# A change to a kernel

A Trainium2 kernel in raw Bass. Each change is traced through the code before it is run; then its result is given, and at the end why.

## The inputs

From the reference program:

~~~python
D_MODEL = 1024
BATCH = 1
SEQ = 1024
DEPTH = 1
PLE_DIM = 256
D_POOL = D_MODEL // 2
POOL_WINDOWS = (2, 4, 8, 16)
N_POOL_GROUPS = len(POOL_WINDOWS)
POOL_GROUP_DIM = D_POOL // N_POOL_GROUPS
SB_HEADS = 8
SB_HEAD_DIM = 64
D_SB = SB_HEADS * SB_HEAD_DIM
Q_BLOCK = 128
D_FF = ((8 * D_MODEL // 3 + 255) // 256) * 256
D_IN = D_POOL + 3 * D_SB + 2 * D_MODEL
RMS_EPS = 1e-6
A_HEADS = 8
A_HEAD_DIM = 64
A_WIDTH = A_HEADS * A_HEAD_DIM
DECAY_LORA = 64
ICLR_LORA = 64
DECAY_SCALE = 0.6065306597
GN_EPS = 64e-5
B_HEADS = 8
QK_NOPE_DIM = 64
QK_ROPE_DIM = 32
V_HEAD_DIM = 64
Q_LORA_RANK = 256
KV_LORA_RANK = 128
B_WIDTH = B_HEADS * V_HEAD_DIM
ROPE_THETA = 10000.0
NORM_EPS = 1e-6
N_BRANCHES = 2
SHIFT_COLS = 3 * A_WIDTH + DECAY_LORA + ICLR_LORA
IN_COLS = SHIFT_COLS + A_WIDTH + Q_LORA_RANK + KV_LORA_RANK + QK_ROPE_DIM + B_WIDTH + N_BRANCHES * D_MODEL
_drawn_inputs = setup_inputs
def setup_inputs(seed=0):
    out = dict(first_inputs(seed))
    for name, value in second_inputs(seed + 1).items():
        if name != "x":
            out[name + "_2"] = value
    return out
def setup_inputs(seed=0):
    import zlib
    import numpy as np
    out = dict(_drawn_inputs(seed))
    spreads = {}
    factors = {'pool_scale': 3.754,
     'norm_ple': 8.0,
     'b_gate_2': 8.0,
     'k_k_2': 48.2,
     'gn_bias_2': 57.728,
     'g_q_2': 8.0,
     'g_kv_2': 7.702,
     'w0_2': 3.371,
     'w_decay_up_2': 6.325,
     'w_iclr_up_2': 2.88,
     'k_a_2': 8.0,
     'gn_gain_2': 8.0}
    for name, (base, spread) in spreads.items():
        noise = np.random.default_rng([zlib.crc32(name.encode()), seed]).standard_normal(out[name].shape)
        drawn = base * np.exp(spread * noise) if base else spread * noise
        out[name] = __import__('jax').numpy.asarray(drawn.astype(out[name].dtype))
    for name, factor in factors.items():
        out[name] = (out[name] * factor).astype(out[name].dtype)
    return out
~~~

## The kernel

This version passes the check below. Parts that the changes do not touch are left out, as marked.

~~~python
from contextlib import ExitStack
import numpy as np
import concourse.bass as bass
from concourse import mybir
F32 = mybir.dt.float32
F32R = mybir.dt.float32r
I32 = mybir.dt.int32
ACT = mybir.ActivationFunctionType
ALU = mybir.AluOpType
AX = mybir.AxisListType
P = 128
D = 1024
S = 1024
# ... lines 14 to 20 stand in the diff
PAIRS = 4
HD = 64
FF = 2816
FF_TILES = FF // P
# ... lines 25 to 28 left out
CH = 64
NC = HALF // CH
LEVELS = 5
ROPE = 32
# ... lines 33 to 46 left out
N_CONST = _at
# ... lines 48 to 55 left out
BLK = {"pool": 0}
TILE = {"pool": 0}
def _stage(name, after, blocks, tiles):
    BLK[name] = BLK[after] + blocks
    TILE[name] = TILE[after] + tiles
# ... lines 61 to 74 left out
    def sem(self, name):
        if name not in self.sems:
            self.sems[name] = self.ctx.enter_context(self.nc.semaphore(name))
        return self.sems[name]
    def at(self, name, offset, shape, dt=F32):
        return self.nc.alloc_sbuf_tensor_at(name, [P, *shape], dt, offset=offset)
def layout(nc, ctx):
    k = Core(nc, ctx)
    kb = 1024
    W = 16512
    K = W + 24 * kb
    H = K + 10 * kb
    X = H + 64 * kb
# ... lines 88 to 92 left out
    k.const = k.at("const", K, [N_CONST])
    k.vec = k.at("vec", V + 12 * kb, [N_VEC])
    k.one = k.at("one", V + 12 * kb + 4 * N_VEC, [1])
    k.h_hi = k.at("h_hi", H, [KT, S], F32R)
    k.h_lo = k.at("h_lo", H + 32 * kb, [KT, S], F32R)
    k.x = k.at("x_res", X, [KT, S])
    k.inv = k.at("inv", V, [S])
# ... lines 100 to 112 left out
    k.u_pad = k.at("u_pad", X, [16 + S])
    k.win = [k.at(f"win{n}", X + (n + 1) * 4160, [16 + S]) for n in range(2)]
    k.pooled = k.at("pooled", X + 3 * 4160, [S])
    k.ya_hi = k.at("ya_hi", C, [4, S], F32R)
    k.ya_lo = k.at("ya_lo", C + 16 * kb, [4, S], F32R)
    k.yb_hi = k.at("yb_hi", C + 32 * kb, [4, S], F32R)
    k.yb_lo = k.at("yb_lo", C + 48 * kb, [4, S], F32R)
# ... lines 120 to 127 stand in the diff
    k.merged = k.at("merged", X, [KT, S])
    k.x_again = k.at("x_again", C, [KT, S])
    k.hid_hi = k.at("hid_hi", C, [SUB, S], F32R)
    k.hid_lo = k.at("hid_lo", C + 32 * kb, [SUB, S], F32R)
# ... lines 132 to 134 left out
    k.cq_hi = k.at("cq_hi", X, [2, S], F32R)
    k.cq_lo = k.at("cq_lo", X + 8 * kb, [2, S], F32R)
# ... lines 137 to 147 left out
    k.mla_vt = k.at("mla_vt", V + 4 * kb, [S])
    k.mla_out = k.at("mla_out", C + 32 * kb, [4, S])
    k.mla_pt = k.at("mla_pt", V + 8 * kb, [2, HALF])
    k.latent = k.at("latent", C + 32 * kb, [3, S])
    k.latent_sq = k.at("latent_sq", C + 44 * kb, [3, S])
    k.latent_std = k.at("latent_std", C + 56 * kb, [2, S])
    k.pos = k.at("pos", V + 4 * kb, [S], I32)
    k.angle = k.at("angle", V + 8 * kb, [S])
    k.turns = k.at("turns", X + 16 * kb, [S])
# ... lines 157 to 164 stand in the diff
    at = X + 3 * 4128
    k.rw_z = k.at("rw_z", at, [S])
    k.rw_sg = k.at("rw_sg", at + 4 * kb, [S])
    k.rw_b = k.at("rw_b", at + 8 * kb, [S])
    k.rw_kk = k.at("rw_kk", at + 12 * kb, [S])
    k.rw_centred = k.at("rw_centred", at + 16 * kb, [HALF])
# ... lines 171 to 182 left out
    at = C + 12 * kb
# ... lines 184 to 192 left out
    k.back = [k.at(f"back{n}", at, [S]) for n, at in enumerate([X + 4 * n * kb for n in (0, 1, 2, 5, 6)] + [C, C + 4 * kb])]
# ... lines 194 to 196 left out
    k.dps = nc.alloc_psum_tensor("dps", [P, 2, S], F32)
    k.aps = nc.alloc_psum_tensor("aps", [P, 4, HALF], F32)
    return k
def const(k, name, lo=0, hi=P):
    a, b = CONST[name]
    return k.const[lo:hi, a:b]
def vec(k, name, n):
    return k.vec[:, bass.ds(n + VEC[name], 1)] if not isinstance(n, int) else k.vec[:, VEC[name] + n:VEC[name] + n + 1]
def one(t, n):
    return t[:, n, :] if isinstance(n, int) else t[:, bass.ds(n, 1), :].rearrange("p a t -> p (a t)")
def dense(k, pe, blk, slot, sub, rhs_hi, rhs_lo, n_k, pair, use, done, rows=P, ready=None,
          first=True, last=True, freed=None):
    pe.wait_ge(k.sem("w_split"), blk + 1)
    if first:
        pe.wait_ge(k.sem(f"pair{pair}_out"), use + 1)
    for t in range(n_k):
        if ready is not None:
            pe.wait_ge(k.sem(ready[0]), ready[1] + t + 1)
        for n, (w, x) in enumerate(((k.w_hi, rhs_hi), (k.w_hi, rhs_lo), (k.w_lo, rhs_hi))):
            for h in range(2):
                mm = k.nc.tensor.matmul(k.dps[0:rows, pair, h * HALF:(h + 1) * HALF], w[:, slot, sub + t, 0:rows],
                                        x(t)[:, h * HALF:(h + 1) * HALF],
                                        start=first and t == 0 and n == 0, stop=last and t == n_k - 1 and n == 2)
        if freed is not None and t < n_k - 1:
            mm.then_inc(k.sem(freed), 1)
    if done is not None:
        mm.then_inc(k.sem(done), 1)
# ... lines 224 to 230 left out
        mm = k.nc.tensor.matmul(k.dps[:, pair, h * HALF:(h + 1) * HALF], w[:, slot, t, :], x[:, t, h * HALF:(h + 1) * HALF],
                                start=n < 2, stop=n >= 6 * KT - 2, skip_group_check=True)
# ... lines 233 to 237 left out
        mm = k.nc.tensor.matmul(k.aps[:, h, :], const(k, "mean"), k.sumsq[:, h * HALF:(h + 1) * HALF],
                                start=True, stop=True)
    mm.then_inc(k.sem("stat_done"), 1)
def fixed_wait(k, act):
    act.wait_ge(k.sem("vec_loaded"), 16)
def gain_of(k, gain, n):
    return k.gain_next[:, n:n + 1] if gain == "next" else vec(k, gain, n)
def split_act(k, act, n, gain=None, src=None):
    src = k.x if src is None else src
    scale = 1.0 if gain is None else gain_of(k, gain, n)
    if not isinstance(n, int):
        fixed_wait(k, act)
    k.nc.scalar.activation(one(k.h_hi, n), one(src, n), ACT.Copy, scale=scale).then_inc(k.sem("h_hi_done"), 1)
def split_dve(k, dve, fill, n, gain=None, src=None):
    src = k.x if src is None else src
    dve.wait_ge(k.sem("h_hi_done"), n + (KT * fill + 1))
    if gain is None:
        ins = k.nc.vector.tensor_tensor(one(k.h_lo, n), one(src, n), one(k.h_hi, n).bitcast(F32), ALU.subtract)
    else:
        ins = k.nc.vector.scalar_tensor_tensor(one(k.h_lo, n), one(src, n), gain_of(k, gain, n),
                                               one(k.h_hi, n).bitcast(F32), ALU.mult, ALU.subtract)
    ins.then_inc(k.sem("h_lo_done"), 1)
def square_wait(k, act, norm, n):
    act.wait_ge(k.sem("sumsq_done"), n + (KT * norm + 1))
def square_act(k, act, norm, n, sq, waited=False):
    if not waited:
        square_wait(k, act, norm, n)
    if not isinstance(n, int) and not waited:
        fixed_wait(k, act)
    k.nc.scalar.activation(sq, one(k.x, n), ACT.Square).then_inc(k.sem("sq_done"), 1)
# ... lines 268 to 272 left out
def sumsq_dve(k, dve, norm, n, sq):
    dve.wait_ge(k.sem("sumsq_done"), n + (KT * norm + 2))
    dve.wait_ge(k.sem("sq_done"), n + (KT * norm + 1))
    k.nc.vector.tensor_tensor(k.sumsq[:, :], k.sumsq[:, :], sq, ALU.add).then_inc(k.sem("sumsq_done"), 1)
# ... lines 277 to 280 left out
def inv_dve(k, dve, norm):
    dve.wait_ge(k.sem("std_done"), norm + 1)
    k.nc.vector.reciprocal(k.inv[:, :], k.std[:, :]).then_inc(k.sem("inv_done"), 1)
    dve.wait_ge(k.sem("inv_done"), norm + 1)
def rows(x):
    return lambda t: x[:, t, :]
def entry_act(k, act, x_t):
    for q in range(4):
        act.dma_start(k.x[:, 2 * q:2 * q + 2, :], x_t[:, 2 * q:2 * q + 2, :]).then_inc(k.sem(f"x_loaded{q}"), 16)
    act.wait_ge(k.sem("vec_loaded"), 16)
    for n in range(KT):
        if n % 2 == 0:
            act.wait_ge(k.sem(f"x_loaded{n // 2}"), 16)
# ... lines 294 to 299 stand in the diff
    for n in range(KT):
        split_dve(k, dve, 0, n, "norm_mix")
        sumsq_dve(k, dve, 0, n, k.sq[n % 2][:, :])
    inv_dve(k, dve, 0)
def pool_pe(k, pe):
    for g in range(POOL_GROUPS):
        dense(k, pe, BLK["pool"] + g, g % 2, 0, rows(k.h_hi), rows(k.h_lo), KT, g % 2, g // 2, "blk_done",
              ready=("h_lo_done", 0) if g == 0 else None)
        if g == 0:
            pe.wait_ge(k.sem("const_loaded"), 16)
            stat(k, pe, 0)
def pool_dve(k, dve):
    v = k.nc.vector
    dve.wait_ge(k.sem("const_loaded"), 16)
    v.memset(k.u_pad[:, 0:16], 0.0).then_inc(k.sem("u_zero"), 1)
    sums = 0
    for g, w in enumerate(WINDOWS):
        dve.wait_ge(k.sem("blk_done"), BLK["pool"] + g + 1)
# ... lines 318 to 320 left out
        v.tensor_tensor(k.u_pad[:, 16:], k.dps[:, g % 2, :], k.inv[:, :], ALU.mult).then_inc(k.sem(f"pair{g % 2}_out"), 1)
        dve.wait_ge(k.sem(f"pair{g % 2}_out"), g // 2 + 2)
        src, reach, step = k.u_pad, 1, 1
        while step < w:
            dst = k.win[0] if src is not k.win[0] else k.win[1]
            v.tensor_tensor(dst[:, reach:], src[:, reach:], src[:, reach - step:16 + S - step],
                            ALU.add).then_inc(k.sem("win_done"), 1)
# ... lines 328 to 334 left out
        v.tensor_tensor(k.pooled[:, 0:16], src[:, 16:32], k.const[:, a:a + 16], ALU.mult).then_inc(k.sem("head_done"), 1)
        v.scalar_tensor_tensor(k.pooled[:, 16:], src[:, 32:], 1.0 / w, k.u_pad[:, 32:], ALU.mult,
                               ALU.subtract).then_inc(k.sem("body_done"), 1)
        dve.wait_ge(k.sem("head_done"), g + 1)
        v.tensor_tensor(k.pooled[:, 0:16], k.pooled[:, 0:16], k.u_pad[:, 16:32], ALU.subtract).then_inc(k.sem("pooled_done"), 1)
        dve.wait_ge(k.sem("pool_hi_done"), g + 1)
        v.tensor_tensor(k.ya_lo[:, g, :], k.pooled[:, :], k.ya_hi[:, g, :].bitcast(F32),
                        ALU.subtract).then_inc(k.sem("pool_lo_done"), 1)
def pool_act(k, act):
    for g in range(POOL_GROUPS):
        act.wait_ge(k.sem("body_done"), g + 1)
        act.wait_ge(k.sem("pooled_done"), g + 1)
# ... lines 347 to 424 stand in the diff
    v.memset(k.sb_q[0][HD:P, :], 0.0)
# ... lines 426 to 496 stand in the diff
        for g in range(2):
            dense(k, pe, blk + g, (j + g) % 2, 0, rows(k.h_hi), rows(k.h_lo), KT, g, use[g], "blk_done")
    def branches(i, j):
        blk, use = i * 6 + (blk0 + 3 * j), [i * 4 + (use0[g] + 2 * j) for g in range(2)]
        dense(k, pe, blk + 2, j, 0, rows(k.ya_hi), rows(k.ya_lo), 4, 0, use[0] + 1, "branch_a_done")
        dense(k, pe, blk + 2, j, 4, rows(k.yb_hi), rows(k.yb_lo), 4, 1, use[1] + 1, "blk_done")
    if ready is None:
# ... lines 504 to 513 left out
def merge_dve(k, dve, blk0, use0):
    v = k.nc.vector
    def gates(i, j):
        blk = i * 6 + (blk0 + 3 * j)
        for g in range(2):
            dve.wait_ge(k.sem("blk_done"), blk + (g + 1))
            v.tensor_tensor(k.tmp[g][:, :], k.dps[:, g, :], k.inv[:, :], ALU.mult).then_inc(k.sem(f"pair{g}_out"), 1)
    def branches(i, j):
        n, blk, use = i * 2 + j, i * 6 + (blk0 + 3 * j), [i * 4 + (use0[g] + 2 * j) for g in range(2)]
        dve.wait_ge(k.sem("branch_a_done"), i * 2 + (j + 1))
        dve.wait_ge(k.sem("gate_done"), i * 4 + (2 * j + 1))
        v.tensor_tensor(one(k.merged, n), k.dps[:, 0, :], k.tmp0[:, :], ALU.mult).then_inc(k.sem("pair0_out"), 1)
        dve.wait_ge(k.sem("blk_done"), blk + 3)
        dve.wait_ge(k.sem("gate_done"), i * 4 + (2 * j + 2))
        v.tensor_tensor(k.tmp1[:, :], k.dps[:, 1, :], k.tmp1[:, :], ALU.mult).then_inc(k.sem("pair1_out"), 1)
        dve.wait_ge(k.sem("pair0_out"), use[0] + 3)
        dve.wait_ge(k.sem("pair1_out"), use[1] + 3)
        v.tensor_tensor(one(k.merged, n), one(k.merged, n), k.tmp1[:, :], ALU.add).then_inc(k.sem("merged_done"), 1)
# ... lines 532 to 543 left out
def merge_act(k, act, use0, bias):
    with act.Fori(0, KT // 2) as i:
        for j in range(2):
            for g in range(2):
                act.wait_ge(k.sem(f"pair{g}_out"), i * 4 + (use0[g] + 2 * j + 2))
                if bias is not None:
                    fixed_wait(k, act)
# ... lines 551 to 553 left out
    act.wait_ge(k.sem("blk_done"), blk_end)
# ... lines 555 to 570 left out
def out_dve(k, dve):
# ... lines 572 to 574 left out
    def add(i, j):
        n = i * 2 + j
        dve.wait_ge(k.sem("blk_done"), i * 2 + (BLK["out"] + j + 1))
# ... lines 578 to 592 left out
    act.wait_ge(k.sem("blk_done"), BLK["out"])
# ... lines 594 to 604 left out
    act.wait_ge(k.sem("blk_done"), BLK["ffn"])
    act.wait_ge(k.sem("pair1_out"), KT // 2 + TILE["out"] // 2 + 1)
# ... lines 607 to 609 left out
def ffn_places():
    before, blk, tile = 0, BLK["ffn"], TILE["ffn"]
    for c, n in enumerate(FF_CHUNKS):
        yield c, n, before, blk, tile, blk + 2 * n, tile + 2 * n
        before, blk, tile = before + n, blk + 2 * n + KT, tile + 2 * n + KT
def ffn_pe(k, pe):
    for c, n_f, before, blk, tile, blk_d, tile_d in ffn_places():
        def gate(i, ready=None):
            dense(k, pe, i * 2 + blk, 0, 0, rows(k.h_hi), rows(k.h_lo), KT, 0, i + tile // 2, "blk_done", ready=ready)
        def up(i):
            dense(k, pe, i * 2 + (blk + 1), 1, 0, rows(k.h_hi), rows(k.h_lo), KT, 1, i + tile // 2, "blk_done")
# ... lines 621 to 629 left out
                dense(k, pe, i * 2 + (blk_d + j), j, 0, rows(k.hid_hi), rows(k.hid_lo), n_f, j, i + tile_d // 2, "blk_done",
                      ready=("hid_lo_done", before) if j == 0 else None)
def ffn_dve(k, dve):
    v = k.nc.vector
    for c, n_f, before, blk, tile, blk_d, tile_d in ffn_places():
        with dve.Fori(0, n_f) as i:
            dve.wait_ge(k.sem("blk_done"), i * 2 + (blk + 1))
            v.tensor_tensor(k.tmp0[:, :], k.dps[:, 0, :], k.inv[:, :], ALU.mult).then_inc(k.sem("pair0_out"), 1)
            dve.wait_ge(k.sem("blk_done"), i * 2 + (blk + 2))
            v.tensor_tensor(k.tmp1[:, :], k.dps[:, 1, :], k.inv[:, :], ALU.mult).then_inc(k.sem("pair1_out"), 1)
            dve.wait_ge(k.sem("silu_done"), i + (before + 1))
            dve.wait_ge(k.sem("pair1_out"), i + (tile // 2 + 2))
# ... lines 642 to 651 left out
                dve.wait_ge(k.sem("blk_done"), i * 2 + (blk_d + j + 1))
# ... lines 653 to 658 left out
    for c, n_f, before, blk, tile, blk_d, tile_d in ffn_places():
        with act.Fori(0, n_f) as i:
            act.wait_ge(k.sem("pair0_out"), i + (tile // 2 + 2))
# ... lines 662 to 675 left out
    b, use = BLK["ple"], TILE["ple"] // 2
# ... lines 677 to 688 left out
    b, use = BLK["ple"], TILE["ple"] // 2
# ... lines 690 to 698 left out
        dve.wait_ge(k.sem("blk_done"), b + GATE_AT[n] + 1)
        v.tensor_tensor(k.tmp[n % 2][:, :], k.dps[:, 0, :], k.inv[:, :], ALU.mult).then_inc(k.sem("pair0_out"), 1)
        dve.wait_ge(k.sem("ple_gate_done"), n + 1)
        dve.wait_ge(k.sem("pair1_out"), use + n + 2)
# ... lines 703 to 720 left out
    b, use = BLK["ple"], TILE["ple"] // 2
    act.wait_ge(k.sem("blk_done"), b)
# ... lines 723 to 731 left out
            act.wait_ge(k.sem("blk_done"), b + PROJ_AT[n // 4] + 1)
        if n >= 4:
            act.wait_ge(k.sem("ple_x_done"), n - 3)
        a.activation(k.p_proj[:, n % 4, :], k.dps[:, 1, :], ACT.Copy).then_inc(k.sem("pair1_out"), 1)
    def sigmoid(n):
        act.wait_ge(k.sem("pair0_out"), use + n + 2)
# ... lines 738 to 759 left out
    act.wait_ge(k.sem("blk_done"), BLK["mla"])
# ... lines 761 to 771 left out
        mm = k.nc.tensor.matmul(k.aps[:, 2 + h, :], const(k, "mean"), k.sumsq[:, h * HALF:(h + 1) * HALF], start=True, stop=True)
# ... lines 773 to 781 left out
def latent_pe(k, pe):
    b = BLK["mla"]
    mul = k.nc.tensor.matmul
# ... lines 785 to 792 left out
        mm = mul(k.aps[:, 2 + h, :], const(k, "mean"), k.latent_sq[:, 2, h * HALF:(h + 1) * HALF], start=True, stop=True)
# ... lines 794 to 796 left out
        mm = mul(k.aps[:, h, :], const(k, "rope_sum", HD, P), k.pe_raw[HD:P, h * HALF:(h + 1) * HALF], start=True, stop=True)
# ... lines 798 to 806 left out
def latent_dve(k, dve):
    v = k.nc.vector
    r = CONST["rope"][0]
    col = lambda n: k.const[:, r + n:r + n + 1]
# ... lines 811 to 826 left out
    dve.wait_ge(k.sem("blk_done"), BLK["mla"] + 1)
    v.tensor_tensor(k.pe_raw[HD:P, :], k.dps[HD:P, 0, :], k.inv[HD:P, :], ALU.mult).then_inc(k.sem("pair0_out"), 1)
    angle(3, 8)
    def take(n, pair, use):
        dve.wait_ge(k.sem("blk_done"), BLK["mla"] + n + 2)
        v.tensor_tensor(k.latent[:, (n + 2) % 3, :], k.dps[:, pair, :], k.inv[:, :], ALU.mult).then_inc(k.sem(f"pair{pair}_out"), 1)
    def low(n, out, gain, at):
        dve.wait_ge(k.sem("latent_hi_done"), n)
        hi, lo = (k.ckv_hi, k.ckv_lo) if gain == "g_kv" else (k.cq_hi, k.cq_lo)
# ... lines 836 to 841 left out
    dve.wait_ge(k.sem("pair0_out"), LATENT_USE + 2)
# ... lines 843 to 855 left out
def latent_act(k, act, std_t):
# ... lines 857 to 860 left out
    def latent(n, pair, use, hi, gain, at):
        act.wait_ge(k.sem(f"pair{pair}_out"), use + 2)
        a.activation(k.latent_sq[:, n, :], k.latent[:, n, :], ACT.Square).then_inc(k.sem("latent_sq_done"), 1)
        a.activation(hi[:, at, :], k.latent[:, n, :], ACT.Copy, scale=vec(k, gain, at)).then_inc(k.sem("latent_hi_done"), 1)
    def root(n, bank, width):
        act.wait_ge(k.sem("latent_stat_done"), n + 1)
        a.activation(k.latent_std[:, n, :], k.aps[:, bank:bank + 2, :].rearrange("p a b -> p (a b)"), ACT.Sqrt, bias=EPS,
                     scale=D / width).then_inc(k.sem("latent_std_done"), 1)
# ... lines 869 to 872 left out
    a.activation(k.mla_k[HD:P, :], k.aps[HD:P, 0:2, :].rearrange("p a b -> p (a b)"), ACT.Copy).then_inc(k.sem("pe_key_done"), 1)
# ... lines 874 to 878 left out
GROUPS = [(b, g, min(4, b + 1 - g)) for b in range(KT) for g in range(0, b + 1, 4)]
# ... lines 880 to 892 left out
def mla_gate_dve(k, dve, i):
    dve.wait_ge(k.sem("blk_done"), mla_block(i))
    k.nc.vector.tensor_tensor(one(k.mla_gate, i), k.dps[:, 0, :], k.inv[:, :], ALU.mult).then_inc(k.sem("pair0_out"), 1)
# ... lines 896 to 901 left out
def mla_pair_pe(k, pe, i, end):
    mul, ident = k.nc.tensor.matmul, const(k, "ident")
    for h in range(2):
        def scores(b):
            n = i * 16 + (8 * h + b + 1)
            r = b % 2
            if b >= 2:
                pe.wait_ge(k.sem("mla_exp_done"), n - 2)
            for lo in range(0, (b + 1) * P, HALF):
                hi = min(lo + HALF, (b + 1) * P)
# ... lines 912 to 918 stand in the diff
            c = i * 2 * N_GROUPS + (N_GROUPS * h + g)
            pe.wait_ge(k.sem("mla_exp_done"), i * 16 + (8 * h + b + 1))
            if g:
                pe.wait_ge(k.sem("mla_pt_done"), c)
            for t in range(n):
                mm = k.nc.tensor.transpose(k.dps[:, 1, t * P:(t + 1) * P], k.mla_p[:, b % 2, (first + t) * P:(first + t + 1) * P], ident)
            mm.then_inc(k.sem("mla_t_done"), 1)
        def values(g):
            b, first, n = GROUPS[g]
            pe.wait_ge(k.sem("mla_pt_done"), i * 2 * N_GROUPS + (N_GROUPS * h + g + 1))
            for t in range(n):
                mm = mul(k.dps[:, 1, HALF + b * HD:HALF + (b + 1) * HD], k.mla_pt[:, g % 2, t * P:(t + 1) * P],
                         k.mla_v[:, h, first + t, :], start=g == 0 and t == 0, stop=first + t == b, skip_group_check=True)
            mm.then_inc(k.sem("mla_pv_done"), 1)
        def ahead(step):
            if h == 0:
                step(k, pe, i, 1)
# ... lines 936 to 947 stand in the diff
        pe.wait_ge(k.sem("mla_v_done"), i * 2 + (h + 1))
        if h:
            pe.wait_ge(k.sem("mla_o_done"), i * 2 + 1)
        g = 0
        for s in range(2, KT + 2):
            if s < KT:
                scores(s)
# ... lines 955 to 968 left out
        mm = k.nc.tensor.transpose(k.aps[:, 2 + b // 4, b % 4 * P:(b % 4 + 1) * P], k.mla_o[:, b, :], ident)
# ... lines 970 to 977 left out
def mla_proj_dve(k, dve, i, h):
    v = k.nc.vector
    use = mla_use(i, h)
    dve.wait_ge(k.sem("mla_proj_done"), i * 3 + (2 * h + 1))
    v.tensor_tensor(k.mla_q[:, :], k.dps[:, 0, :], k.inv_q[:, :], ALU.mult).then_inc(k.sem("pair0_out"), 1)
    dve.wait_ge(k.sem("pair0_out"), use + 2)
    v.tensor_tensor(k.mla_q[HD:P, :], k.mla_q[HD:P, :], k.trig[HD:P, :], ALU.mult).then_inc(k.sem("mla_q_done"), 1)
    if h:
        dve.wait_ge(k.sem("blk_done"), mla_block(i) + 1)
# ... lines 987 to 989 left out
    v.tensor_tensor(k.mla_vt[HD:P, :], k.dps[HD:P, 0, :], k.inv_kv[HD:P, :], ALU.mult).then_inc(k.sem("pair0_out"), 1)
def mla_pair_dve(k, dve, i, end):
    v = k.nc.vector
    for h in range(2):
        for b in range(KT):
# ... lines 995 to 997 left out
            v.tensor_reduce(k.mla_max[:, r, 0:1], k.aps[:, 2 * r:2 * r + 2, :].rearrange("p a b -> p (a b)")[:, 0:(b + 1) * P],
                            AX.X, ALU.max).then_inc(k.sem("mla_max_done"), 1)
# ... lines 1000 to 1021 left out
            act.wait_ge(k.sem("mla_vtr_done"), i * 2 + (h + 1))
# ... lines 1023 to 1040 left out
                act.wait_ge(k.sem("pair0_out"), i * MLA_USES + (MLA_USE0 + 2))
# ... lines 1042 to 1045 left out
        self.sem, self.names = sem, names
# ... lines 1047 to 1060 left out
RW_USES = 5
# ... lines 1062 to 1074 left out
    def at(self, steps, name):
        n = len(steps.names)
        return self.i * (2 * n) + (self.g * n + steps.names.index(name) + 1)
# ... lines 1078 to 1085 left out
HEADS = tuple(slice(h * HD, (h + 1) * HD) for h in range(2))
# ... lines 1087 to 1089 left out
    for head in HEADS:
        mm = k.nc.tensor.matmul(out[head], lhs[head], rhs[head], start=start, stop=stop, skip_group_check=True)
    return mm
def rw_pe(k, pe):
    mul = k.nc.tensor.matmul
# ... lines 1095 to 1097 left out
    for n, use in enumerate((RW_USE0 + 1, RW_USE1)):
# ... lines 1099 to 1106 left out
def rw_pair_pe(k, pe, i, before):
    mul = k.nc.tensor.matmul
    blk, use0, use1 = rw_block(i), i * RW_USES + (RW_USE0 + 1), i * RW_USES + RW_USE1
    pe.wait_ge(k.sem("rw_up_loaded"), i * 16 + 16)
    for n, (use, done) in enumerate(((use0, "rw_w_done"), (use1, "rw_a_done"))):
# ... lines 1112 to 1118 left out
        mm = mul(k.aps[:, h, :], const(k, "headsum"), k.rw_e[:, h * HALF:(h + 1) * HALF], start=True, stop=True)
# ... lines 1120 to 1122 left out
    first, last = Half(k, i, 0), Half(k, i, 1)
# ... lines 1124 to 1127 left out
def rw_half_pe(k, pe, u, before, tiles):
# ... lines 1129 to 1132 left out
    def fill(n):
        nonlocal filled
        for at in range(filled, min(filled + n, 6 * KT * len(tiles))):
            lo = at % (6 * KT)
            dense_part(k, pe, *tiles[at // (6 * KT)], "blk_done", lo, lo + 1)
        filled = min(filled + n, 6 * KT * len(tiles))
    def free(name):
# ... lines 1140 to 1144 left out
    def turned(name, lhs):
        ident = const(k, "pair_ident")
# ... lines 1147 to 1175 left out
        mm = both(k, bank(k, "v_tm")[:, c * CH:(c + 1) * CH], k.rw_v[:, t], const(k, "pair_ident"))
# ... lines 1177 to 1213 left out
        at = slice(c % 2 * HD, (c % 2 + 1) * HD)
# ... lines 1215 to 1228 left out
        mm = both(k, k.aps[:, 3, t], m["u"][:, c, :], m["arbt"][:, c, :], start=False)
# ... lines 1230 to 1242 left out
    dve.wait_ge(k.sem("blk_done"), BLK["rwkv"] + 2)
    v.tensor_tensor(k.rw_r, k.dps[:, 0, :], k.inv[:, :], ALU.mult).then_inc(k.sem("pair0_out"), 1)
    dve.wait_ge(k.sem("pair0_out"), RW_USE0 + 2)
# ... lines 1246 to 1261 left out
def rw_pair_dve(k, dve, i, before):
    v = k.nc.vector
    blk, use = rw_block(i), (i * RW_USES + (RW_USE0 + 1), i * RW_USES + RW_USE1)
    def take(n, seq, pair, nth):
        dve.wait_ge(k.sem("blk_done"), blk + (n + 1))
        v.tensor_tensor(seq, k.dps[:, pair, :], k.inv[:, :], ALU.mult).then_inc(k.sem(f"pair{pair}_out"), 1)
        dve.wait_ge(k.sem(f"pair{pair}_out"), use[pair] + (nth + 2))
# ... lines 1269 to 1277 left out
    dve.wait_ge(k.sem("pair0_out"), use[0] + 3)
# ... lines 1279 to 1297 left out
    first, last = Half(k, i, 0), Half(k, i, 1)
# ... lines 1299 to 1308 left out
def rw_ahead_dve(k, dve, u, steps):
# ... lines 1310 to 1314 left out
    mul = lambda name, x, y: v.tensor_tensor(out[name], x, y, ALU.mult)
    for n in steps:
        name = AHEAD.names[n]
        if name == "rp":
            u.wait(dve, EXPS, "p")
            ins = mul("rp", k.rw_r[:, ts], p[:, :])
        elif name == "kkp":
            u.wait(dve, EXPS, "pp")
            ins = mul("kkp", k.rw_kk[:, ts], pp[:, :])
# ... lines 1324 to 1437 left out
def rw_pair_act(k, act, i, before, w_up, branches, gates):
# ... lines 1439 to 1456 left out
    first, last = Half(k, i, 0), Half(k, i, 1)
# ... lines 1458 to 1485 left out
def rw_half_act(k, act, u, before, after, branches, gates):
# ... lines 1487 to 1489 left out
    def copy(name):
        u.wait(act, PRODUCTS, name)
        a.activation(flat(m[name]), bank(k, name), ACT.Copy).then_inc(k.sem("rw_copy"), 1)
# ... lines 1493 to 1522 left out
def rw_result_act(k, act, u, step):
    a = k.nc.scalar
    done = k.sem("rw_y_copy")
# ... lines 1526 to 1538 left out
def back_tile(k, n):
    hi, lo = (k.yb2_hi, k.yb2_lo) if n < PAIRS else (k.ya2_hi, k.ya2_lo)
# ... lines 1541 to 1555 left out
def back_pool(k, pool):
    for n in range(BACK):
        hi, lo = back_tile(k, n)
# ... lines 1559 to 1578 left out
def merge2_dve(k, dve):
    v = k.nc.vector
    def scale(n, g):
# ... lines 1582 to 1785 left out
def stream(i):
    blocks = []
    def put(*parts):
        b, at = np.zeros((P, SUB, P), np.float32), 0
        for a in parts:
            b[:, at:at + a.shape[1], :a.shape[2]] = a
            at += a.shape[1]
        blocks.append(b)
    col = lambda w, n: tiles(w)[:, :, n * P:(n + 1) * P]
    w_in = i["w_in"][0]
    q0, k0, v0, a0, b0 = 4, 8, 12, 16, 24
# ... lines 1797 to 1806 stand in the diff
        put(col(i["w_branch_a"][0], n), col(i["w_branch_b"][0], n))
    for n in range(KT):
        put(col(i["w_out"][0], n))
    f = 0
    for n_f in FF_CHUNKS:
        for t in range(f, f + n_f):
            put(col(i["w_ffn_gate"][0], t))
            put(col(i["w_ffn_up"][0], t))
# ... lines 1815 to 1821 left out
    w_in = i["w_in_2"]
# ... lines 1823 to 1827 left out
    turned = np.r_[half:ROPE, 0:half]
# ... lines 1829 to 1851 left out
    def put(name, a):
        a = a.reshape(-1, P).T
        v[:, VEC[name]:VEC[name] + a.shape[1]] = a
# ... lines 1855 to 1879 left out
~~~

## The check

Each version is built for the chip and then run in the instruction-level simulator with its race detector on. The run must end, and the outputs must be finite and agree with the reference within bounds. A version can fail by a data race, a semaphore race, a deadlock, NaN or inf, wrong values, a read of memory that it has not written, or a refusal by the build. The simulator fills memory that was never written with NaN and refuses most reads of bytes that still belong to an earlier tile.

## Change 1, to the kernel above

~~~diff
--- before.py
+++ after.py
@@ -14,7 +14,7 @@
 HALF = 512
 KT = D // P
 SUB = 8
-NEG = -1.0e30
+NEG = -2.0 ** 100
 EPS = 1e-6
 POOL_GROUPS = 4
 WINDOWS = (2, 4, 8, 16)
@@ -120,8 +120,8 @@
     k.sb_q = [k.at(f"sb_q{h}", X + 4 * h * kb, [S]) for h in range(2)]
     k.sb_k = k.at("sb_k", X + 8 * kb, [S])
     k.sb_v = k.at("sb_v", X + 12 * kb, [KT, P])
-    k.sb_a = k.at("sb_a", X + 16 * kb, [2, S])
-    k.sb_f = k.at("sb_f", X + 24 * kb, [2, S])
+    k.sb_a = k.at("sb_a", X + 16 * kb, [2 * S])
+    k.sb_f = k.at("sb_f", X + 24 * kb, [2 * S])
     k.sb_vt = k.at("sb_vt", V + 4 * kb, [S])
     k.sb_o = k.at("sb_o", V + 4 * kb, [KT, P])
     k.sb_at = k.at("sb_at", V + 8 * kb, [2, HALF])
@@ -157,8 +157,11 @@
     k.pe_raw = k.at("pe_raw", X + 20 * kb, [S])
     free = V + 12 * kb + 4 * N_VEC + 32
     k.mla_max = k.at("mla_max", free, [2, 2])
-    k.gain_next = k.at("gain_next", free + 192, [KT])
+    k.gain_next = k.at("gain_next", free + 192 + 1024, [KT])
     k.mla_sum = k.at("mla_sum", free + 32, [2, 2, KT])
+    k.ident_r = k.at("ident_r", free + 192, [P], F32R)
+    k.sb_mask_r = k.at("sb_mask_r", free + 192 + 512, [P], F32R)
+    k.mla_mask_r = k.at("mla_mask_r", K + 4 * N_CONST + 32 + 512, [P], F32R)
     k.zero = k.at("zero", free + 160, [1])
     k.rw_pad = [k.at(f"rw_{name}", X + 4128 * n, [S + 1]) for n, name in enumerate("rkv")]
     k.rw_r, k.rw_k, k.rw_v = (t[:, 1:S + 1] for t in k.rw_pad)
@@ -294,6 +297,9 @@
         split_act(k, act, n, "norm_mix")
         square_act(k, act, 0, n, k.sq[n % 2][:, :])
     inv_act(k, act, 0)
+    act.wait_ge(k.sem("const_loaded"), 16)
+    for out, name in ((k.ident_r, "ident"), (k.sb_mask_r, "sb_mask"), (k.mla_mask_r, "mla_mask")):
+        k.nc.scalar.activation(out[:, :], const(k, name), ACT.Copy).then_inc(k.sem("masks_done"), 1)
 def entry_dve(k, dve):
     dve.wait_ge(k.sem("vec_loaded"), 16)
     sumsq_begin(k, dve, 0)
@@ -347,78 +353,109 @@
         k.nc.scalar.activation(k.ya_hi[:, g, :], k.pooled[:, :], ACT.Copy).then_inc(k.sem("pool_hi_done"), 1)
 UNITS = [(0, b) for b in range(KT)] + [(1, b) for b in range(KT - 1, -1, -1)]
 N_UNITS = len(UNITS)
+SMALL = HALF // P
+HALVES = [(0,), (1,), (2,), (3,), (0, 1), (2, 3), (0, 1), (2, 3)]
+HALVES += [(0, 1), (2, 3), (0, 1), (2, 3), (0,), (1,), (2,), (3,)]
+PREV = [max((v for v in range(u) if set(HALVES[v]) & set(HALVES[u])), default=None) for u in range(N_UNITS)]
 TURNS = [(u, first, min(4, b + 1 - first)) for u, (h, b) in enumerate(UNITS) for first in range(0, b + 1, 4)]
 N_TURNS = len(TURNS)
 UNIT_END = [max(g for g, t in enumerate(TURNS) if t[0] == u) for u in range(N_UNITS)]
 HEAD_END = [max(g for g, t in enumerate(TURNS) if UNITS[t[0]][0] == h) for h in range(2)]
+def turned_after(s):
+    upto = lambda s: s - (3 if s < N_UNITS and UNITS[s][1] < SMALL else 2) if s >= 0 else -1
+    done = max([upto(r) for r in range(s)], default=-1)
+    return range(max(done, -1) + 1, upto(s) + 1)
+def sb_part(t, u):
+    return t[:, HALVES[u][0] * HALF:HALVES[u][0] * HALF + (UNITS[u][1] + 1) * P]
 def unit_turns(u):
     return [g for g, t in enumerate(TURNS) if t[0] == u]
 def sb_z(k, u):
-    return k.aps[:, 2 * (u % 2):2 * (u % 2) + 2, :].rearrange("p a b -> p (a b)")
+    return sb_part(k.aps[:, :, :].rearrange("p a b -> p (a b)"), u)
 def sb_turned(k, g):
     return k.dps[:, 1 - g % 2, 0:HALF]
 def sb_sums(k, h):
     return k.dps[:, 1 - h, HALF:]
 def sb_pe(k, pe):
+    pe.wait_ge(k.sem("sb_pad_done"), 1)
+    pe.wait_ge(k.sem("masks_done"), 3)
+    sb_pair_pe(k, pe, 0, None)
+    with pe.Fori(1, PAIRS) as i:
+        sb_pair_pe(k, pe, i, i - 1)
+    sb_result_pe(k, pe, PAIRS - 1)
+def sb_result_pe(k, pe, i):
+    pe.wait_ge(k.sem("sb_o_done"), i * 2 + 2)
+    for b in range(KT):
+        mm = k.nc.tensor.transpose(k.aps[:, b // 4, b % 4 * P:(b % 4 + 1) * P], k.sb_o[:, b, :], const(k, "ident"))
+    mm.then_inc(k.sem("sb_ot_done"), 1)
+def sb_pair_pe(k, pe, i, before):
     mul, ident = k.nc.tensor.matmul, const(k, "ident")
-    pe.wait_ge(k.sem("sb_pad_done"), 1)
-    with pe.Fori(0, PAIRS) as i:
-        blk, use = i * 4 + BLK["sb"], i * 2 + TILE["sb"] // 2
-        dense(k, pe, blk, 0, 0, rows(k.h_hi), rows(k.h_lo), KT, 0, use, "blk_done")
-        dense(k, pe, blk + 1, 1, 0, rows(k.h_hi), rows(k.h_lo), KT, 1, use, "blk_done")
-        dense(k, pe, blk + 2, 0, 0, rows(k.h_hi), rows(k.h_lo), KT, 0, use + 1, "blk_done")
-        def scores(u):
-            h, b = UNITS[u]
-            if u >= 2:
-                pe.wait_ge(k.sem("sb_beta_done"), i * N_UNITS + (u - 1))
-            for lo in range(0, (b + 1) * P, HALF):
-                hi = min(lo + HALF, (b + 1) * P)
-                mm = mul(sb_z(k, u)[:, lo:hi], k.sb_q[h][:, b * P:(b + 1) * P], k.sb_k[:, lo:hi],
-                         start=True, stop=False, skip_group_check=True)
-            mm = mul(sb_z(k, u)[:, b * P:(b + 1) * P], ident, const(k, "sb_mask"), start=False, stop=True, skip_group_check=True)
-            mm.then_inc(k.sem("sb_z_done"), 1)
-        def turn(g):
-            u, first, n = TURNS[g]
-            pe.wait_ge(k.sem("sb_a_done"), i * N_UNITS + (u + 1))
-            if g >= 2:
-                pe.wait_ge(k.sem("sb_at_done"), i * N_TURNS + (g - 1))
-            for t in range(n):
-                mm = k.nc.tensor.transpose(sb_turned(k, g)[:, t * P:(t + 1) * P], k.sb_a[:, u % 2, (first + t) * P:(first + t + 1) * P], ident)
-            mm.then_inc(k.sem("sb_t_done"), 1)
-        def values(g):
-            u, first, n = TURNS[g]
-            h, b = UNITS[u]
-            pe.wait_ge(k.sem("sb_at_done"), i * N_TURNS + (g + 1))
-            for t in range(n):
-                mm = mul(sb_sums(k, h)[:, b * HD:(b + 1) * HD], k.sb_at[:, g % 2, t * P:(t + 1) * P],
-                         k.sb_v[:, first + t, h * HD:(h + 1) * HD], start=g in (0, HEAD_END[0] + 1) and t == 0,
-                         stop=first + t == b, skip_group_check=True)
-            mm.then_inc(k.sem("sb_pv_done"), 1)
+    blk, use = i * 4 + BLK["sb"], i * 2 + TILE["sb"] // 2
+    branch = (lambda t: one(k.ya_hi, i), lambda t: one(k.ya_lo, i), 1)
+    part = (rows(k.h_hi), rows(k.h_lo), KT)
+    def turn_values():
         pe.wait_ge(k.sem("pair0_out"), use + 2)
-        pe.wait_ge(k.sem("pair1_out"), use + 2)
-        pe.wait_ge(k.sem("sb_y_done"), i + 1)
-        scores(0)
-        pe.wait_ge(k.sem("pair0_out"), use + 3)
         for b in range(KT):
             mm = k.nc.tensor.transpose(k.aps[:, 2 + b // 4, (b % 4) * P:(b % 4 + 1) * P], k.sb_vt[:, b * P:(b + 1) * P], ident)
         mm.then_inc(k.sem("sb_vtr_done"), 1)
-        pe.wait_ge(k.sem("sb_v_done"), i + 1)
-        scores(1)
-        for s in range(2, N_UNITS + 2):
-            if s < N_UNITS:
-                scores(s)
-            for g in unit_turns(s - 2):
+    if before is None:
+        dense(k, pe, blk, 0, 0, *part, 0, use, "blk_done")
+        dense(k, pe, blk + 1, 1, 0, *part, 1, use, "blk_done")
+        turn_values()
+        dense(k, pe, blk + 2, 0, 0, *part, 0, use + 1, "blk_done")
+        pe.wait_ge(k.sem("pool_lo_done"), POOL_GROUPS)
+        dense(k, pe, blk + 3, 1, 0, *branch, 1, use + 1, "blk_done")
+    else:
+        dense(k, pe, blk, 0, 0, *branch, 1, use, "blk_done")
+        sb_result_pe(k, pe, before)
+        dense(k, pe, blk + 1, 1, 0, *part, 0, use, "blk_done")
+        dense(k, pe, blk + 2, 0, 0, *part, 1, use + 1, "blk_done")
+        turn_values()
+        dense(k, pe, blk + 3, 1, 0, *part, 0, use + 1, "blk_done")
+    def scores(u):
+        h, b = UNITS[u]
+        if PREV[u] is not None:
+            pe.wait_ge(k.sem("sb_beta_done"), i * N_UNITS + (PREV[u] + 1))
+        if u in (2, 3):
+            pe.wait_ge(k.sem("sb_v_done"), i + 1)
+        if b >= SMALL and UNITS[u - 1][1] < SMALL:
+            pe.wait_ge(k.sem("pair0_out"), use + 3)
+        for lo in range(0, (b + 1) * P, HALF):
+            hi = min(lo + HALF, (b + 1) * P)
+            mm = mul(sb_z(k, u)[:, lo:hi], k.sb_q[h][:, b * P:(b + 1) * P], k.sb_k[:, lo:hi],
+                     start=True, stop=False, skip_group_check=True)
+        mm = mul(sb_z(k, u)[:, b * P:(b + 1) * P], k.ident_r[:, :], k.sb_mask_r[:, :], start=False, stop=True, skip_group_check=True)
+        mm.then_inc(k.sem("sb_z_done"), 1)
+    def turn(g):
+        u, first, n = TURNS[g]
+        pe.wait_ge(k.sem("sb_a_done"), i * N_UNITS + (u + 1))
+        if g >= 2:
+            pe.wait_ge(k.sem("sb_at_done"), i * N_TURNS + (g - 1))
+        for t in range(n):
+            mm = k.nc.tensor.transpose(sb_turned(k, g)[:, t * P:(t + 1) * P], sb_part(k.sb_a, u)[:, (first + t) * P:(first + t + 1) * P], ident)
+        mm.then_inc(k.sem("sb_t_done"), 1)
+    def values(g):
+        u, first, n = TURNS[g]
+        h, b = UNITS[u]
+        pe.wait_ge(k.sem("sb_at_done"), i * N_TURNS + (g + 1))
+        for t in range(n):
+            mm = mul(sb_sums(k, h)[:, b * HD:(b + 1) * HD], k.sb_at[:, g % 2, t * P:(t + 1) * P],
+                     k.sb_v[:, first + t, h * HD:(h + 1) * HD], start=g in (0, HEAD_END[0] + 1) and t == 0,
+                     stop=first + t == b, skip_group_check=True)
+        mm.then_inc(k.sem("sb_pv_done"), 1)
+    pe.wait_ge(k.sem("sb_k_done"), i + 1)
+    pe.wait_ge(k.sem("sb_y_done"), i + 1)
+    for s in range(N_UNITS + 2):
+        if s < N_UNITS:
+            scores(s)
+        if s == SMALL - 1:
+            pe.wait_ge(k.sem("pair0_out"), use + 3)
+            pe.wait_ge(k.sem("pair1_out"), use + 3)
+        for u in turned_after(s):
+            for g in unit_turns(u):
                 turn(g)
                 if g:
                     values(g - 1)
-        values(N_TURNS - 1)
-        pe.wait_ge(k.sem("pool_lo_done"), POOL_GROUPS)
-        pe.wait_ge(k.sem("sb_o_done"), i * 2 + 1)
-        dense(k, pe, blk + 3, 1, 0, lambda t: one(k.ya_hi, i), lambda t: one(k.ya_lo, i), 1, 1, use + 1, "blk_done")
-        pe.wait_ge(k.sem("sb_o_done"), i * 2 + 2)
-        for b in range(KT):
-            mm = k.nc.tensor.transpose(k.aps[:, b // 4, b % 4 * P:(b % 4 + 1) * P], k.sb_o[:, b, :], ident)
-        mm.then_inc(k.sem("sb_ot_done"), 1)
+    values(N_TURNS - 1)
 def sb_dve(k, dve):
     v = k.nc.vector
     v.memset(k.zero[:, :], 0.0)
@@ -426,71 +463,101 @@
     v.memset(k.sb_q[1][0:HD, :], 0.0).then_inc(k.sem("sb_pad_done"), 1)
     dve.wait_ge(k.sem("sb_pad_done"), 1)
     dve.sem_inc(k.sem("sb_y_done"), 1)
-    with dve.Fori(0, PAIRS) as i:
-        blk, use = i * 4 + BLK["sb"], i * 2 + TILE["sb"] // 2
-        dve.wait_ge(k.sem("blk_done"), blk + 1)
-        for h, head in enumerate(HEADS):
-            ins = v.scalar_tensor_tensor(k.sb_q[h][head, :], k.dps[head, 0, :], HD ** -0.5, k.inv[head, :], ALU.mult, ALU.mult)
-        ins.then_inc(k.sem("pair0_out"), 1)
-        dve.wait_ge(k.sem("blk_done"), blk + 2)
-        v.tensor_tensor(k.sb_k[:, :], k.dps[:, 1, :], k.inv[:, :], ALU.mult).then_inc(k.sem("pair1_out"), 1)
-        dve.wait_ge(k.sem("blk_done"), blk + 3)
-        v.tensor_tensor(k.sb_vt[:, :], k.dps[:, 0, :], k.inv[:, :], ALU.mult).then_inc(k.sem("pair0_out"), 1)
-        for u in range(N_UNITS):
-            w = (UNITS[u][1] + 1) * P
-            fail, a = k.sb_f[:, u % 2, :], k.sb_a[:, u % 2, :]
-            n = i * N_UNITS + (u + 1)
-            back = fail[:, 0:w][:, ::-1]
-            dve.wait_ge(k.sem("sb_f_done"), n)
-            v.tensor_tensor_scan(back, back, k.zero[:, 0:1].to_broadcast([P, w]), 1.0, ALU.mult, ALU.add).then_inc(k.sem("sb_scan_done"), 1)
-            dve.wait_ge(k.sem("sb_scan_done"), n)
-            dve.wait_ge(k.sem("sb_beta_done"), n)
-            v.tensor_tensor(a[:, 0:w - 1], a[:, 0:w - 1], fail[:, 1:w], ALU.mult).then_inc(k.sem("sb_a_done"), 1)
+    sb_pair_dve(k, dve, 0, None)
+    with dve.Fori(1, PAIRS) as i:
+        sb_pair_dve(k, dve, i, i - 1)
+    sb_result_dve(k, dve, PAIRS - 1)
+def sb_result_dve(k, dve, i):
+    dve.wait_ge(k.sem("sb_yb_hi_done"), i + 1)
+    k.nc.vector.tensor_tensor(one(k.yb_lo, i), k.aps[:, 0:2, :].rearrange("p a b -> p (a b)"), one(k.yb_hi, i).bitcast(F32),
+                              ALU.subtract).then_inc(k.sem("sb_y_done"), 1)
+def sb_pair_dve(k, dve, i, before):
+    v = k.nc.vector
+    blk = i * 4 + BLK["sb"]
+    n_v, n_q, n_k = (1, 2, 3) if before is None else (2, 3, 4)
+    def branch():
         dve.wait_ge(k.sem("sb_ya_hi_done"), i + 1)
         v.scalar_tensor_tensor(one(k.ya_lo, i), k.dps[:, 1, :], vec(k, "pool_scale", i), one(k.ya_hi, i).bitcast(F32),
                                ALU.mult, ALU.subtract).then_inc(k.sem("pair1_out"), 1)
-        dve.wait_ge(k.sem("sb_yb_hi_done"), i + 1)
-        v.tensor_tensor(one(k.yb_lo, i), k.aps[:, 0:2, :].rearrange("p a b -> p (a b)"), one(k.yb_hi, i).bitcast(F32),
-                        ALU.subtract).then_inc(k.sem("sb_y_done"), 1)
+    if before is not None:
+        branch()
+        sb_result_dve(k, dve, before)
+    dve.wait_ge(k.sem("blk_done"), blk + n_v)
+    v.tensor_tensor(k.sb_vt[:, :], k.dps[:, 0, :], k.inv[:, :], ALU.mult).then_inc(k.sem("pair0_out"), 1)
+    dve.wait_ge(k.sem("blk_done"), blk + n_q)
+    for h, head in enumerate(HEADS):
+        ins = v.scalar_tensor_tensor(k.sb_q[h][head, :], k.dps[head, 1, :], HD ** -0.5, k.inv[head, :], ALU.mult, ALU.mult)
+    ins.then_inc(k.sem("pair1_out"), 1)
+    dve.wait_ge(k.sem("blk_done"), blk + n_k)
+    for t, done in ((slice(0, HALF), "sb_k_done"), (slice(HALF, S), "pair0_out")):
+        v.tensor_tensor(k.sb_k[:, t], k.dps[:, 0, t], k.inv[:, t], ALU.mult).then_inc(k.sem(done), 1)
+    if before is None:
+        branch()
+    for u in range(N_UNITS):
+        fail, a, w = sb_part(k.sb_f, u), sb_part(k.sb_a, u), (UNITS[u][1] + 1) * P
+        n = i * N_UNITS + (u + 1)
+        back = fail[:, ::-1]
+        dve.wait_ge(k.sem("sb_f_done"), n)
+        v.tensor_tensor_scan(back, back, k.zero[:, 0:1].to_broadcast([P, w]), 1.0, ALU.mult, ALU.add).then_inc(k.sem("sb_scan_done"), 1)
+        dve.wait_ge(k.sem("sb_scan_done"), n)
+        dve.wait_ge(k.sem("sb_beta_done"), n)
+        v.tensor_tensor(a[:, 0:w - 1], a[:, 0:w - 1], fail[:, 1:w], ALU.mult).then_inc(k.sem("sb_a_done"), 1)
 def sb_act(k, act):
+    sb_pair_act(k, act, 0, None)
+    with act.Fori(1, PAIRS) as i:
+        sb_pair_act(k, act, i, i - 1)
+    sb_result_act(k, act, PAIRS - 1)
+def sb_result_act(k, act, i):
+    act.wait_ge(k.sem("sb_ot_done"), i + 1)
+    fixed_wait(k, act)
+    k.nc.scalar.activation(one(k.yb_hi, i), k.aps[:, 0:2, :].rearrange("p a b -> p (a b)"), ACT.Copy).then_inc(k.sem("sb_yb_hi_done"), 1)
+def sb_pair_act(k, act, i, before):
     a = k.nc.scalar
-    def copy(i, g):
+    def copy(g):
         u, first, n = TURNS[g]
         act.wait_ge(k.sem("sb_t_done"), i * N_TURNS + (g + 1))
         if g >= 2:
             act.wait_ge(k.sem("sb_pv_done"), i * N_TURNS + (g - 1))
         a.activation(k.sb_at[:, g % 2, 0:n * P], sb_turned(k, g)[:, 0:n * P], ACT.Copy).then_inc(k.sem("sb_at_done"), 1)
-    def take(i, h):
+    def take(h):
         act.wait_ge(k.sem("sb_pv_done"), i * N_TURNS + (HEAD_END[h] + 1))
         a.activation(k.sb_o[:, :, h * HD:(h + 1) * HD], sb_sums(k, h).rearrange("p (a b) -> p a b", a=KT), ACT.Copy).then_inc(k.sem("sb_o_done"), 1)
-    with act.Fori(0, PAIRS) as i:
-        act.wait_ge(k.sem("sb_vtr_done"), i + 1)
-        for s in range(N_UNITS + 2):
-            if s < N_UNITS:
-                z, w = sb_z(k, s), (UNITS[s][1] + 1) * P
-                act.wait_ge(k.sem("sb_z_done"), i * N_UNITS + (s + 1))
-                if s >= 2:
-                    act.wait_ge(k.sem("sb_a_done"), i * N_UNITS + (s - 1))
-                a.activation(k.sb_f[:, s % 2, 0:w], z[:, 0:w], ACT.Sigmoid, scale=-1.0).then_inc(k.sem("sb_f_done"), 1)
-            if s == 0:
-                a.activation(k.sb_v[:, :, :].rearrange("p a b -> p (a b)"), k.aps[:, 2:4, :].rearrange("p a b -> p (a b)"),
-                             ACT.Copy).then_inc(k.sem("sb_v_done"), 1)
-            if s >= 2:
-                for g in unit_turns(s - 2):
-                    copy(i, g)
-            if s < N_UNITS:
-                if s >= 2:
-                    act.wait_ge(k.sem("sb_t_done"), i * N_TURNS + (UNIT_END[s - 2] + 1))
-                a.activation(k.sb_a[:, s % 2, 0:w], z[:, 0:w], ACT.Sigmoid).then_inc(k.sem("sb_beta_done"), 1)
-            if s == KT + 3:
-                take(i, 0)
-        take(i, 1)
-        act.wait_ge(k.sem("blk_done"), i * 4 + (BLK["sb"] + 4))
+    def branch(n):
+        act.wait_ge(k.sem("blk_done"), i * 4 + (BLK["sb"] + n))
         fixed_wait(k, act)
         a.activation(one(k.ya_hi, i), k.dps[:, 1, :], ACT.Copy, scale=vec(k, "pool_scale", i)).then_inc(k.sem("sb_ya_hi_done"), 1)
-        act.wait_ge(k.sem("sb_ot_done"), i + 1)
-        fixed_wait(k, act)
-        a.activation(one(k.yb_hi, i), k.aps[:, 0:2, :].rearrange("p a b -> p (a b)"), ACT.Copy).then_inc(k.sem("sb_yb_hi_done"), 1)
+    if before is not None:
+        branch(1)
+        sb_result_act(k, act, before)
+    act.wait_ge(k.sem("sb_vtr_done"), i + 1)
+    a.activation(k.sb_v[:, :, :].rearrange("p a b -> p (a b)"), k.aps[:, 2:4, :].rearrange("p a b -> p (a b)"),
+                 ACT.Copy).then_inc(k.sem("sb_v_done"), 1)
+    if before is None:
+        branch(4)
+    def beta(u):
+        if PREV[u] is not None:
+            act.wait_ge(k.sem("sb_t_done"), i * N_TURNS + (UNIT_END[PREV[u]] + 1))
+        a.activation(sb_part(k.sb_a, u), sb_z(k, u), ACT.Sigmoid).then_inc(k.sem("sb_beta_done"), 1)
+    betas = turned = 0
+    for s in range(N_UNITS + 2):
+        if s < N_UNITS:
+            act.wait_ge(k.sem("sb_z_done"), i * N_UNITS + (s + 1))
+            if PREV[s] is not None:
+                act.wait_ge(k.sem("sb_a_done"), i * N_UNITS + (PREV[s] + 1))
+            a.activation(sb_part(k.sb_f, s), sb_z(k, s), ACT.Sigmoid, scale=-1.0).then_inc(k.sem("sb_f_done"), 1)
+            if s == betas and (PREV[s] is None or PREV[s] < turned):
+                beta(s)
+                betas += 1
+        for u in turned_after(s):
+            for g in unit_turns(u):
+                copy(g)
+            turned = u + 1
+        while betas <= min(s, N_UNITS - 1) and (PREV[betas] is None or PREV[betas] < turned):
+            beta(betas)
+            betas += 1
+        if s == KT + 3:
+            take(0)
+    take(1)
 def merge_pe(k, pe, blk0, use0, ready=None):
     def gates(i, j):
         blk, use = i * 6 + (blk0 + 3 * j), [i * 4 + (use0[g] + 2 * j) for g in range(2)]
@@ -912,7 +979,7 @@
                 mm = mul(k.aps[:, 2 * r + lo // HALF, 0:hi - lo], k.mla_q[:, b * P:(b + 1) * P], k.mla_k[:, lo:hi],
                          start=True, stop=False, skip_group_check=True)
             at = b * P % HALF
-            mm = mul(k.aps[:, 2 * r + b * P // HALF, at:at + P], ident, const(k, "mla_mask"), start=False, stop=True, skip_group_check=True)
+            mm = mul(k.aps[:, 2 * r + b * P // HALF, at:at + P], k.ident_r[:, :], k.mla_mask_r[:, :], start=False, stop=True, skip_group_check=True)
             mm.then_inc(k.sem("mla_s_done"), 1)
         def turn(g):
             b, first, n = GROUPS[g]
@@ -936,12 +1003,11 @@
             elif not end:
                 step(k, pe, i + 1, 0)
         pe.wait_ge(k.sem("pair0_out"), mla_use(i, h) + 3)
-        for b in range(KT):
-            mm = mul(k.dps[:, 1, b * HD:(b + 1) * HD], k.mla_vt[HD:P, b * P:(b + 1) * P], const(k, "ident", HD, P)[:, HD:P],
-                     start=True, stop=True)
-        mm.then_inc(k.sem("mla_vtr_done"), 1)
         pe.wait_ge(k.sem("mla_q_done"), i * 2 + (h + 1))
         scores(0)
+        for b in range(KT):
+            mm = k.nc.tensor.transpose(k.dps[:, 1, b * HD:(b + 1) * HD], k.mla_vt[HD:P, b * P:(b + 1) * P], const(k, "ident", HD, P)[:, HD:P])
+        mm.then_inc(k.sem("mla_vtr_done"), 1)
         if h == 0:
             pe.wait_ge(k.sem("mla_out_done"), i + 1)
         scores(1)
@@ -1797,10 +1863,10 @@
     for g in range(POOL_GROUPS):
         put(col(w_in, g))
     for g in range(PAIRS):
-        put(col(w_in, q0 + g))
-        put(col(w_in, k0 + g))
-        put(col(w_in, v0 + g))
-        put(i["w_pool"][0, g][:, None, :])
+        projections = [col(w_in, at + g) for at in (v0, q0, k0)]
+        branch = i["w_pool"][0, g][:, None, :]
+        for part in (*projections, branch) if g == 0 else (branch, *projections):
+            put(part)
     for n in range(KT):
         put(col(w_in, a0 + n))
         put(col(w_in, b0 + n))
~~~

### Trace

1. Hunks in order.
- `NEG` becomes -2^100.
- `sb_a` and `sb_f` become flat `[2 * S]`, same bytes.
- `gain_next` moves to free+1216. `ident_r` (free+192), `sb_mask_r` (free+704) and `mla_mask_r` (in the K area) are new F32R tiles.
- `entry_act` waits `const_loaded`, makes three copies and increments `masks_done`.
- The sb stage gets `HALVES`, `PREV`, `turned_after` and `sb_part`. Scores rotate over the four `aps` banks, tiles go v, q, k, and the branch tile leads every pair but pair 0. `sb_k_done` is new.
- MLA uses the F32R mask matmul. The `mla_vt` turn becomes a transpose and moves after `scores(0)`.
- `stream` reorders weight blocks.

2. Bytes. `mla_sum` ends at free+160 and `zero` at free+164. `ident_r` covers 192..704, `sb_mask_r` 704..1216, `gain_next` 1216..1248, so the printed ones are disjoint. The size of V, `N_VEC`, and what sits at K + 4*N_CONST + 32 are left out, so a total cannot be formed.

3. Are the F32R operands legal and exact? ACT writes each under its F32R name, from `const`, after `const_loaded` ≥ 16. The identity holds 0 and 1. A mask of 0 and -2^100 is a power of two, so rounding to a shorter mantissa keeps it, and 0 times it is 0. The mask matmul has `start=False` on columns whose bits the score matmul just set, so it adds. PE waits `masks_done` ≥ 3 before its first sb work, and MLA follows on the same queue.

4. Weight order. Pair 0 streams v, q, k, branch, and PE takes blk (v, slot 0), blk+1 (q, slot 1), blk+2 (k, slot 0), blk+3 (branch, slot 1). Later pairs stream branch, v, q, k with the same slots. DVE has `(1, 2, 3)` and `(2, 3, 4)`, and ACT has `branch(4)` and `branch(1)`. These agree.

5. Pair counts. Pair 0: pair0 holds v then k, pair1 holds q then branch. Later: pair1 holds branch then q, pair0 holds v then k. Each has two evacuations per trip, matching `use = i*2 + ...`. The k evacuation is split: the first half increments `sb_k_done`, the second `pair0_out`, so still one `pair0_out` for k. No wait is off by one.

6. Units: b = 0..3 in banks 0..3; u=4..11 alternate (0,1) and (2,3); u=12..15 use single banks. `PREV` = None x4, 1,3,4,5,6,7,8,9,10,10,11,11. `turned_after`: s=3 gives 0; s=4 gives 1,2; s=5 gives 3; then one each until s=11 gives 9; s=12 none; s=13 gives 10; 14 gives 11; 15 gives 12; 16 gives 13,14; 17 gives 15. All sixteen appear once, in order.

7. Can ACT and PE lock up?
- At s=0..3 ACT runs f and beta at once, and `betas`=4. At s=3 PE `turn(0)` needs `sb_a_done` 1, which DVE gives; `copy(0)` follows.
- At s=4 `scores(4)` needs beta 2, held. f(4) needs `sb_a_done` 2. `PREV[4]`=1 < `turned`=1 is false, so beta(4) waits until after copies 1 and 2, whose turns PE issues without beta(4).
- s=6: `scores(6)` needs beta 5, issued at s=4's end.
- s=12: f(12) runs and beta(12) is deferred. s=13: f(13) needs only a_done 11; unit 10 is copied; then betas 12 and 13. s=14: beta(14) after unit 11. s=15: beta(15) at once. s=16 and 17 drain.
PE and ACT use the same turn list, and no wait points forward.

8. Overwrites inside a pair. f(u) waits `sb_a_done` of `PREV[u]`, so DVE has read the old fail half. beta(u) waits `sb_t_done` through `UNIT_END[PREV[u]]`, so PE has read the old a half. `scores(u)` waits beta of `PREV[u]`, the last reader of those banks. For u=4, `PREV`=1 covers unit 0 too, since ACT's queue is strict FIFO by the Trainium skill's PSUM page. Bank pairs in flight stay disjoint.

9. Do early scores read half of `sb_k` too soon? Units 0..3 touch columns below 512, behind `sb_k_done`. Unit 4 is the first beyond, and `b >= SMALL and UNITS[u - 1][1] < SMALL` waits `pair0_out` use+3. q precedes k on DVE, whose queue is FIFO too, so it is covered.

10. The removed `sb_o_done` i*2+1 wait: the next pair's branch tile writes `dps[:, 1]`, whose upper bank held head 0's sums. `take(0)` reads them at s=11. Its partner is `values(N_TURNS - 1)`, which waits `sb_at_done` for the last of 24 copies, issued on ACT after `take(0)`. FIFO on ACT orders the read. The even `turned` bank is read by copies under that same count. Head 1's sums lie in `dps[:, 0]`, overwritten by v only after `sb_result_pe` waits `sb_o_done` 2*before+2.

11. `aps` across pairs. Result transposes write banks 0,1 after all betas, behind `take(1)`. `scores(0)`, `scores(1)` wait `sb_y_done` i+1: one initial increment plus i results. Value turns write banks 2,3, and units 2 and 3 wait `sb_v_done`. `dps` is reused at s=3 only after both pair counts reach use+3, so branch and k are evacuated.

12. `sb_vt` and `sb_o` both lie at V + 4 KiB. DVE writes `sb_vt` of pair i after `blk_done` of the v tile, which PE issues after the transposes reading `sb_o`; matmuls complete in program order. ACT's `take` writes `sb_o` after `sb_vtr_done`. The alias holds. `sb_v` is written after `sb_vtr_done` too, hence after the old values matmuls.

13. Pair 0 start: `turn_values` needs only v. ACT copies `sb_v` and then waits `blk_done` at `BLK["sb"] + 4`, which PE reaches after `pool_lo_done` 4 without waiting on `sb_v_done`. Tail: the final result on all three engines closes pair 3, and merge follows on PE behind `sb_o_done` 8. The merge's own ready wait is left out.

14. MLA: the transpose takes `mla_vt[HD:P]`, 64 by 128, with a 64 by 64 identity at the same partitions, giving 128 by 64 fp32, eight filling one `dps` bank. The `pair0_out` wait still precedes it. `scores(0)` uses `aps` only, needs `mla_q_done` from DVE, and does not need `mla_vtr_done`; ACT's vtr wait is met right after. No cycle appears in the printed lines.

15. Weighing: no printed line yields a fault. The riskiest new access is the branch tile over head 0's sums, closed by the `sb_at_done` wait in `values(N_TURNS - 1)` with ACT FIFO. What remains is unseen placement around the new mask tiles. The forecast is a pass.

Verdict before the run: it passes the check (chance of passing: 82 in 100).

### Result

The version passed the check. It also gave the right result on a Trainium2 chip.

## Why change 1 passed

A near version read memory that it had not written, or went out of bounds:

~~~text
RuntimeError: Attempt to read data for sbuf tensor ident_r_122 (id: 79) accessed memory that's potentially conflicting with
  - gain_next_120 (line 80, 
~~~

From that version to this one:

~~~diff
--- before.py
+++ after.py
@@ -158,5 +158,5 @@
     free = V + 12 * kb + 4 * N_VEC + 32
     k.mla_max = k.at("mla_max", free, [2, 2])
-    k.gain_next = k.at("gain_next", free + 192, [KT])
+    k.gain_next = k.at("gain_next", free + 192 + 1024, [KT])
     k.mla_sum = k.at("mla_sum", free + 32, [2, 2, KT])
     k.ident_r = k.at("ident_r", free + 192, [P], F32R)
~~~

The likeliest place to break was the SBUF map around `free`, where tiles are placed by hand. In the passing version `k.mla_sum` ends at free+160 and `k.zero` at free+164. `k.ident_r` takes 128 × 4 = 512 bytes, free+192 to free+704, and `k.sb_mask_r` runs on to free+1216. The line `k.gain_next = k.at("gain_next", free + 192 + 1024, [KT])` puts the 32-byte gain tile at free+1216 to free+1248, clear of both.

The near version differs in that line alone: `free + 192` laid `gain_next` on the first 32 bytes of `ident_r`. Its message names exactly this pair: a read of `ident_r_122` "potentially conflicting with" `gain_next_120`. The message as printed does not name the reading instruction; the printed readers of `ident_r` are the mask matmuls with `k.ident_r[:, :]` in the sb and MLA scores. The rule comes from the check and the message: the simulator refuses most reads of bytes that still belong to another tile.

The reordered sb stage also holds. Scores wait `sb_beta_done` at `PREV[u] + 1`. The next branch tile may overwrite head 0's sums only after `values(N_TURNS - 1)` has waited for the last of 24 `sb_at` copies, which ACT issues after `take(0)`. By the Trainium skill's PSUM page, ACT's queue is strict FIFO.

The trace in hindsight. The forecast was right. Step 2 decided it: its intervals, 192..704, 704..1216 and 1216..1248, recount correctly and are what the near version breaks, although step 15 ranked the branch tile over head 0's sums as the riskier access. The `PREV` list, the `turned_after` order and the 24 copies also recount. Steps 2, 13 and 14 rested partly on left-out lines: the neighbours of `mla_mask_r`, the merge's ready wait, and unprinted MLA waits. Step 3's account of F32R rounding is not stated by the Trainium skill. The simulator pass settles those doubts for the check, and the chip run gave the right result with the F32R masks.

To carry over. When a change adds tiles at hand-written SBUF offsets, add up start and end in bytes for every printed tile placed from the same base, and check that any older tile at a reused offset was moved, or that the accesses are ordered and neither tile is written between the other's write and its reads, as with `sb_vt` and `sb_o`.
